# A change to a kernel

A Trainium2 kernel in Tile. Each change is traced through the code before it is run; then its result is given, and at the end why.

## The inputs

From the reference program:

~~~python
D_MODEL = 1024
BATCH = 1
SEQ = 256
DEPTH = 2
CHUNK = 64
N_MIXERS = 2
N_CONV_LAYERS = (DEPTH + 1) // 2
N_MLA_LAYERS = DEPTH // 2
D_FF = 2816
FFN_RES_WEIGHT = 0.5
CONV_WIDTH = 31
N_HEADS = 8
QK_NOPE = 128
QK_ROPE = 64
V_HEAD = 128
Q_LORA = 512
KV_LORA = 256
ROPE_THETA = 10000.0
Q_BLOCK = 128
RMS_EPS = 1e-6
POS_OFFSET_MAX = 65536
kernel_name = "hybrid_conformer_conv_mla_macaron"
_drawn_inputs = setup_inputs
def setup_inputs(seed: int = 0) -> dict:
    key = jax.random.key(seed)
    ks = jax.random.split(key, 24)
    f32 = jnp.float32
    def w(k, shape, fan_in):
        return jax.random.normal(k, shape, f32) * (fan_in ** -0.5)
    def gain(k, shape):
        return 1.0 + 0.02 * jax.random.normal(k, shape, f32)
    x = jax.random.normal(ks[0], (BATCH, SEQ, D_MODEL), f32)
    offset = jax.random.randint(ks[1], (BATCH, 1), 0, POS_OFFSET_MAX, dtype=jnp.int32)
    positions = offset + jnp.arange(SEQ, dtype=jnp.int32)[None, :]
    return {
        "x": x,
        "positions": positions,
        "ffn_norm1": gain(ks[2], (DEPTH, D_MODEL)),
        "ffn1_w1": w(ks[3], (DEPTH, D_MODEL, D_FF), D_MODEL),
        "ffn1_w3": w(ks[4], (DEPTH, D_MODEL, D_FF), D_MODEL),
        "ffn1_w2": w(ks[5], (DEPTH, D_FF, D_MODEL), D_FF),
        "mix_norm": gain(ks[6], (DEPTH, D_MODEL)),
        "ffn_norm2": gain(ks[7], (DEPTH, D_MODEL)),
        "ffn2_w1": w(ks[8], (DEPTH, D_MODEL, D_FF), D_MODEL),
        "ffn2_w3": w(ks[9], (DEPTH, D_MODEL, D_FF), D_MODEL),
        "ffn2_w2": w(ks[10], (DEPTH, D_FF, D_MODEL), D_FF),
        "conv_w_pw1": w(ks[11], (N_CONV_LAYERS, D_MODEL, 2 * D_MODEL), D_MODEL),
        "conv_w_dw": w(ks[12], (N_CONV_LAYERS, CONV_WIDTH, D_MODEL), CONV_WIDTH),
        "conv_norm": gain(ks[13], (N_CONV_LAYERS, D_MODEL)),
        "conv_w_pw2": w(ks[14], (N_CONV_LAYERS, D_MODEL, D_MODEL), D_MODEL),
        "mla_w_a": w(ks[15], (N_MLA_LAYERS, D_MODEL, Q_LORA + KV_LORA + QK_ROPE), D_MODEL),
        "mla_q_norm": gain(ks[16], (N_MLA_LAYERS, Q_LORA)),
        "mla_kv_norm": gain(ks[17], (N_MLA_LAYERS, KV_LORA)),
        "mla_w_uq": w(ks[18], (N_MLA_LAYERS, Q_LORA, N_HEADS, QK_NOPE + QK_ROPE), Q_LORA),
        "mla_w_ukv": w(ks[19], (N_MLA_LAYERS, KV_LORA, N_HEADS, QK_NOPE + V_HEAD), KV_LORA),
        "mla_w_o": w(ks[20], (N_MLA_LAYERS, N_HEADS * V_HEAD, D_MODEL), N_HEADS * V_HEAD),
        "final_norm": gain(ks[21], (D_MODEL,)),
    }
def setup_inputs(seed=0):
    import zlib
    import numpy as np
    out = dict(_drawn_inputs(seed))
    spreads = {}
    factors = {'ffn_norm1': 4.755,
     'mix_norm': 4.206,
     'ffn_norm2': 5.764,
     'conv_norm': 3.963,
     'mla_q_norm': 8.0,
     'mla_kv_norm': 8.0,
     'final_norm': 2.762}
    for name, (base, spread) in spreads.items():
        noise = np.random.default_rng([zlib.crc32(name.encode()), seed]).standard_normal(out[name].shape)
        drawn = base * np.exp(spread * noise) if base else spread * noise
        out[name] = __import__('jax').numpy.asarray(drawn.astype(out[name].dtype))
    for name, factor in factors.items():
        out[name] = (out[name] * factor).astype(out[name].dtype)
    return out
~~~

## The kernel

This version passes the check below. Parts that the changes do not touch are left out, as marked.

~~~python
import math
from contextlib import ExitStack
import numpy as np
import concourse.bass as bass
import concourse.tile as tile
from concourse import mybir
from concourse.masks import make_identity
from concourse._compat import with_exitstack
F32 = mybir.dt.float32
F32R = mybir.dt.float32r
BF16 = mybir.dt.bfloat16
I32 = mybir.dt.int32
AF = mybir.ActivationFunctionType
ALU = mybir.AluOpType
AX = mybir.AxisListType
P = 128
D = 1024
S = 256
NT = S // P
KT = D // P
DFF = 2816
NF = DFF // P
HB = 2048
CHUNK = 64
TAPS = 31
PAD = TAPS - 1
H = 8
NOPE = 128
ROPE = 64
VH = 128
QL = 512
KVL = 256
THETA = 10000.0
EPS = 1e-6
RAW_BUFS = 4
W_BUFS = 4
WARM = 23
PIECES = 2
BEHIND = 6
FAST = (0, 2, 4, 6, 8)
CONV_DVE = ((0, 0, 22, 0), (0, 0, 31, 1), (2, 0, 31, 2), (3, 22, 31, 2), (5, 0, 31, 2), (7, 0, 25, None))
CONV_POOL = ((0, 22, 31, 0), (1, 0, 31, 0), (1, 0, 31, 1), (3, 0, 22, 2), (6, 0, 25, None))
CONV_PE = ((6, 25, 31), (7, 25, 31))
CONV_FIRST = (0, 1)
CONV_LAST = (6, 7)
CONV_QUAD = 4
PH = 4
QO = 9
QT = S // PH
CONV_ORDER = (0, 2, 1, 3, 4, 5, 6, 7)
CONV_PLAIN = 4
SCALE = float((NOPE + ROPE) ** -0.5)
GCOL = {}
# ... lines 54 to 58 left out
NG = _n
def _parts(x, n, bits):
    out = []
    for _ in range(n):
        e = math.frexp(x)[1] - bits
        p = math.floor(x * 2.0 ** -e) * 2.0 ** e
        out.append(p)
        x -= p
    return out + [x]
@with_exitstack
def trunk(ctx: ExitStack, tc: tile.TileContext, x, xt, pos, invf, gains, gfin, wdw, wq,
          f1w13, f1w2, f2w13, f2w2, cw1, cw2, wa, wuq, wukv, wo, out):
    nc = tc.nc
    const = ctx.enter_context(tc.tile_pool(name="const", bufs=1))
    rawp = ctx.enter_context(tc.tile_pool(name="raw", bufs=RAW_BUFS))
    wp = ctx.enter_context(tc.tile_pool(name="w", bufs=W_BUFS))
    xp = ctx.enter_context(tc.tile_pool(name="x", bufs=1))
    tmp = ctx.enter_context(tc.tile_pool(name="tmp", bufs=2))
    small = ctx.enter_context(tc.tile_pool(name="small", bufs=4))
    dram = ctx.enter_context(tc.tile_pool(name="dram", bufs=1, space=bass.MemoryType.DRAM))
    ps = ctx.enter_context(tc.tile_pool(name="ps", bufs=1, space=bass.MemoryType.PSUM))
    n_uid = [0]
    def uid(s):
        n_uid[0] += 1
        return f"{s}_{n_uid[0]}"
    BANKS = {"A": 4, "B": 3, "C": 1}
    def bank(tag, name):
        return ps.tile([P, 512], F32, tag=tag, name=uid(name), bufs=BANKS[tag])
# ... lines 87 to 108 left out
    def order(ins, first):
        tc.add_manual_dep(ins.ins, first.name, mybir.DependencyInfo(
            mybir.DependencyClass.NoSync, mybir.DependencyReason.DATA), reason="order")
    def behind(ins):
        for first in ahead_of.get(ins.ins.engine, [])[-BEHIND:]:
            order(ins, first)
    def load(src, pieces=1):
        if isinstance(src, tuple) and src[0] == "fast":
            return load_fast(src[1])
        if isinstance(src, tuple):
            raw = rawp.tile([P, HB], F32, tag="raw", name=uid("raw"))
# ... lines 120 to 122 left out
        raw = rawp.tile([P, HB], F32, tag="raw", name=uid("raw"))
        hi = wp.tile([P, HB], F32R, tag="hi", name=uid("hi"))
        lo = wp.tile([P, HB], F32R, tag="lo", name=uid("lo"))
# ... lines 126 to 134 left out
    def load_fast(src):
        raw = rawp.tile([P, HB], F32, tag="raw", name=uid("raw"))
        sums = rawp.tile([P, HB], F32, tag="raw", name=uid("sums"))
# ... lines 138 to 144 left out
        for x, cols in ((raw, ((0, 512), (1024, 2048))), (sums, ((0, 1024), (1024, 2048)))):
            hi = wp.tile([P, HB], F32R, tag="hi", name=uid("hi"))
            lo = wp.tile([P, HB], F32R, tag="lo", name=uid("lo"))
# ... lines 148 to 152 left out
    def urgent(f):
        def g(*args, **kw):
            traced = nc.cur_bb.bb.instructions
            n = len(traced)
            with tc.high_priority():
                r = f(*args, **kw)
            last = {ins.engine: ins for ins in traced[n:]}
            for engine, ins in last.items():
                ahead_of.setdefault(engine, []).append(ins)
            return r
        return g
    def slots(b):
        return 2 if isinstance(blocks[b], tuple) and blocks[b][0] == "fast" else 1
    def load_ahead(ahead=W_BUFS - 2):
        b = n_used[0]
        while b < len(blocks) and slots(b) <= ahead:
            ahead -= slots(b)
            b += 1
        load_to(b)
    def load_to(last):
        while len(loaded) < last:
            loaded.append(load(blocks[len(loaded)], PIECES))
    def weights(n=1, more=True, ahead=W_BUFS - 2):
        out = []
        for _ in range(n):
            n_used[0] += 1
            if more:
                load_ahead(ahead)
            else:
                load_ahead(0)
            out.append(loaded[n_used[0] - 1])
        return out
    G = const.tile([P, NG], F32, name="G")
    h = [const.tile([P, D], F32, name=f"h{tb}") for tb in range(NT)]
    nc.scalar.dma_start(G, gains)
    xraw = rawp.tile([P, HB], F32, tag="raw", name="xraw")
    xk = xraw.rearrange("p (k t) -> p k t", t=S)
    nc.scalar.dma_start(xk[:, 1:2], xt[:, 1:2])
    first_raw = [rawp.tile([P, HB], F32, tag="raw", name=uid("raw")) for _ in range(2)]
    first_dma = []
    def fetch(to, src):
        dma = nc.sync.dma_start(to, src)
        if first_dma:
            order(dma, first_dma[-1].ins)
        first_dma.append(dma)
# ... lines 198 to 205 left out
    ident = const.tile([P, P], F32, name="ident")
    make_identity(nc, ident)
    neghalf = const.tile([P, 1], F32, name="neghalf")
    nc.gpsimd.memset(neghalf, -0.5)
    nc.scalar.activation(const.tile([P, 1], F32, name="silu"), neghalf, AF.Silu)
    still = const.tile([P, 256], BF16, name="still")
    nc.vector.memset(still, 0.0)
    def keep_warm(n, tag="C", after=None):
        b = bank(tag, "warm")
        for _ in range(n):
            mm = nc.tensor.matmul(b[:, :256], still[:, :P], still, start=True, stop=True)
            if after is not None:
                order(mm, after.ins)
    keep_warm(WARM)
    def mm3(o, ah, al, bh, bl, start, stop, after=()):
        mm = nc.tensor.matmul(o, ah, bl, start=start, stop=False)
        for a in after:
            order(mm, a.ins)
        nc.tensor.matmul(o, ah, bh, start=False, stop=False)
        return nc.tensor.matmul(o, al, bh, start=False, stop=stop)
    def some(o, kinds, ah, al, bh, bl, start, stop):
        for n, kind in enumerate(kinds):
            mm = nc.tensor.matmul(o, al if kind == "x" else ah, bl if kind == "l" else bh,
                                  start=start and n == 0, stop=stop and n == len(kinds) - 1)
        return mm
    def tbs(tb):
        return slice(tb * P, (tb + 1) * P)
    def rstd(src, n, name, scale_in=1.0):
        ss = small.tile([P, 2], F32, tag="ss", name=uid("ss"))
        for i in range(2):
            squares(ss, src, n, i, scale_in)
        return power(ss, n, name)
    def squares(ss, src, n, i, scale_in=1.0):
        nh = n // 2
        junk = tmp.tile([P, 512], F32, tag="s", name=uid("junk"))
        nc.scalar.activation(junk[:, :nh], src[:, i * nh:(i + 1) * nh], AF.Square, scale=scale_in,
                             accum_out=ss[:, i:i + 1])
    def power(ss, n, name):
        ms = small.tile([P, 2], F32, tag="ms", name=uid("ms"))
        nc.gpsimd.tensor_tensor(ms[:, 0:1], ss[:, 0:1], ss[:, 1:2], op=ALU.add)
        nc.gpsimd.tensor_scalar(ms[:, 1:2], ms[:, 0:1], 1.0 / n, EPS, op0=ALU.mult, op1=ALU.add)
        r = small.tile([P, 1], F32, tag="r", name=uid(name))
        nc.gpsimd.tensor_tensor(r, ms[:, 1:2], neghalf, op=ALU.pow)
        return r
    def transposed(src, q, n, after=(), turned=None):
        b = bank("B", "tp")
        for j in range(n):
            tp = nc.tensor.transpose(b[:, j * P:(j + 1) * P], src[:, (q + j) * P:(q + j + 1) * P], ident)
            if turned is not None:
                turned.append(tp)
            for a in after:
                order(tp, a.ins)
        return b
    @urgent
    def split_rows(src, q, n, gcol, dh, dl, tb, after=(), low_after=(), turned=None):
# ... lines 261 to 272 left out
    class Norm:
        def __init__(self, gname, half=False):
            self.col = GCOL[gname]
            self.half = half
            self.whole = False
            self.xh = xp.tile([P, KT, S], F32R, tag="Xh", name=uid("Xh"))
            self.xl = xp.tile([P, KT, S], F32R, tag="Xl", name=uid("Xl"))
            self.r = [None] * NT
            self.rh = [None] * NT
            self.turned = ()
            self.between = None
        def part(self, tb, q, after=(), low_after=()):
            split_rows(h[tb], 4 * q, 4, self.col, self.xh, self.xl, tb, after, low_after,
                       self.between if tb == 1 else None)
        @urgent
        def rms(self, tb):
            self.r[tb] = rstd(h[tb], D, "R")
            if self.half:
                r = small.tile([P, 1], F32, tag="rh", name=uid("rh"))
                nc.gpsimd.tensor_scalar(r, self.r[tb], 0.5, None, op0=ALU.mult)
                self.rh[tb] = r
        def early(self, i):
            if i == 1:
                self.part(0, 0)
            elif i == 2:
                self.part(0, 1)
                self.rms(0)
            elif i == 3:
                self.part(1, 0)
        def late(self):
            if not self.whole:
                self.part(1, 1)
                self.rms(1)
    @urgent
    def first_rows(X):
        act_last = dve_last = None
        for i in range(2):
            loaded.append((wp.tile([P, HB], F32R, tag="hi", name=uid("hi")),
                           wp.tile([P, HB], F32R, tag="lo", name=uid("lo"))))
# ... lines 312 to 331 left out
    class Plain:
        def __init__(self, gname, act):
            self.col = GCOL[gname]
            self.x = xp.tile([P, KT, S], F32, tag="Xh", name=uid("Xp"))
            self.ss = [small.tile([P, 2], F32, tag="ss", name=uid("ss")) for _ in range(NT)]
            self.turned = []
            self.dg = [xp.tile([P, P], F32, tag=f"dR{tb}", name=uid("dR")) for tb in range(NT)]
        @urgent
        def half(self, tb, i):
            squares(self.ss[tb], h[tb], D, i)
            if tb == 0 and i == 1:
                nc.scalar.activation(small.tile([P, 1], F32, tag="silu", name="sigm"), self.ss[0][:, 1:], AF.Sigmoid)
        @urgent
        def diagonal(self, tb):
            r = power(self.ss[tb], D, "R")
            nc.vector.tensor_scalar(self.dg[tb], ident, r, None, op0=ALU.mult)
        @urgent
        def turn(self, tb, q, after=()):
# ... lines 350 to 363 left out
        def early(self, i):
            self.half(i // 2, i % 2)
            if i % 2 == 1:
                self.diagonal(i // 2)
            if i == 2:
                for q in range(2):
                    self.turn(0, q)
        def late(self, after):
            for q in range(2):
                self.turn(1, q, after)
    class Final:
        def __init__(self, act):
            self.act = act
            self.gf = act.tile([P, D], F32, tag="gf", name="gf")
            nc.sync.dma_start(self.gf, gfin.partition_broadcast(P))
            self.e = [None] * NT
            self.n = [0] * NT
            self.y = {}
        def piece(self, tb, c):
            n = c.stop - c.start
            t = self.act.tile([P, 512], F32, tag="hg", name=uid("hg"), bufs=4)
            q = small.tile([P, 1], F32, tag="fq", name=uid("fq"))
            junk = tmp.tile([P, 512], F32, tag="s", name=uid("junk"))
# ... lines 387 to 390 left out
            if self.n[tb] < D:
                e = small.tile([P, 1], F32, tag="fe", name=uid("fe"))
# ... lines 393 to 395 left out
            r = small.tile([P, 1], F32, tag="r", name=uid("R"))
            m = small.tile([P, 1], F32, tag="ms", name=uid("ms"))
# ... lines 398 to 406 left out
    class Rows:
        def __init__(self, zh, zl, nk, last=False, sh=None, sl=None):
            self.zh, self.zl, self.nk, self.last = zh, zl, nk, last
            self.sh, self.sl = sh, sl
            self.o = {(tb, d): bank("A", "o") for tb in range(NT) for d in range(2)}
            self.begun = set()
            self.early = max(i for i in range(nk // 2 - 2) if sh is None or i not in FAST)
        def begin(self, key):
            first = key not in self.begun
            self.begun.add(key)
            return first
        def mm(self, part, i, tb, d, o, key, f1, o0=0, o1=512, after=()):
            hi, lo = part
            for j in range(2):
                f = 2 * i + j
                c = slice(j * D + d * 512 + o0, j * D + d * 512 + o1)
                mm3(o, self.zh[:, f, tbs(tb)], self.zl[:, f, tbs(tb)], hi[:, c], lo[:, c], self.begin(key),
                    f == f1 - 1, after)
        def block(self, i):
            part, = weights(1, True, W_BUFS - 1)
            for tb in range(NT):
                for d in range(2):
                    apart = self.last and (tb, d) == (1, 1)
                    self.mm(part, i, tb, d, self.o[tb, d], (tb, d), 2 * self.early + 2 if apart else self.nk)
# ... lines 431 to 447 left out
        def fold(self):
            p1, q6, p5, q7 = self.p
            left, right = slice(0, 512), slice(512, D)
            s1, w, z = (tmp.tile([P, 512], F32, tag="s", name=uid("fold")) for _ in range(3))
            v, y = (tmp.tile([P, 512], F32, tag="g", name=uid("fold")) for _ in range(2))
# ... lines 453 to 461 left out
        def finish(self, make_next, act):
            nb = self.nk // 2
            parts = weights(2)
            def add(tb, c, o):
                nc.vector.tensor_add(h[tb][:, c], o, h[tb][:, c])
            if self.last:
# ... lines 468 to 485 left out
    def ffn(X, make_next, beside=lambda: None):
        with tc.tile_pool(name=uid("ffn"), bufs=1) as act:
            return ffn_in(act, X, make_next, beside)
    def ffn_in(act, X, make_next, beside):
        Gh = act.tile([P, NF, S], F32R, tag="Gh", name=uid("Gh"))
        Gl = act.tile([P, NF, S], F32R, tag="Gl", name=uid("Gl"))
        Sh = act.tile([P, 3 * len(FAST), P], F32R, tag="Sh", name=uid("Sh"))
        Sl = act.tile([P, 3 * len(FAST), P], F32R, tag="Sl", name=uid("Sl"))
        first = {}
        def split(dh, dl, x):
            nc.scalar.copy(dh, x)
            nc.vector.tensor_sub(dl, x, dh.bitcast(F32))
        def combine(i, b0, b1):
            n = FAST.index(i)
            sx = act.tile([P, 4, P], F32, tag="sx", name=uid("sx"))
            v = sx.rearrange("p s (i q) -> p s i q", q=32)
            sub = lambda o, a, b: nc.gpsimd.tensor_tensor(o, a, b, op=ALU.subtract)
            sub(v[:, 3], b1[:, 0], b1[:, 1])
            sub(v[:, 0], b0[:, 0], v[:, 3])
            sub(v[:, 1], b1[:, 0], b0[:, 0])
            sub(v[:, 2], b0[:, 1], v[:, 0])
            split(Sh[:, 3 * n:3 * n + 3, :], Sl[:, 3 * n:3 * n + 3, :], sx[:, :3, :])
            split(Gh[:, 2 * i, tbs(1)], Gl[:, 2 * i, tbs(1)], sx[:, 3, :])
        def turn(c, tb, w, g):
            n = w // P
            t = act.tile([P, 512], F32, tag="gt", name=uid("gt"), bufs=2)
            nc.vector.transpose(t[:, :w], g[:, :w].rearrange("p (t j q) -> p j t q", t=n, q=32))
            d = dram.tile([P, w], F32, tag="gd", name=uid("gd"), bufs=4)
# ... lines 514 to 516 left out
            b = act.tile([P, 512], F32, tag="gb", name=uid("gb"), bufs=3)
# ... lines 518 to 528 left out
        for c in range(6):
# ... lines 530 to 567 left out
            for tb in range(NT):
                s = tmp.tile([P, 512], F32, tag="s", name=uid("s"))
                nc.scalar.activation(s[:, :w], u[0, tb][:, :w], AF.Silu, scale=X.r[tb])
                g = tmp.tile([P, 512], F32, tag="g", name=uid("g"))
                nc.vector.scalar_tensor_tensor(g[:, :w], u[0, tb][:, w:] if both else u[1, tb], X.rh[tb], s[:, :w],
                                               op0=ALU.mult, op1=ALU.mult)
                turn(c, tb, w, g)
        o = Rows(Gh, Gl, NF, make_next is Final, Sh, Sl)
        for i in range(NF // 2 - 2):
            (o.fast if i in FAST else o.block)(i)
            beside()
        return o.finish(make_next, act)
    def conv(X, make_next):
        with tc.tile_pool(name="conv", bufs=1) as act:
            return conv_in(act, X, make_next)
    def conv_in(act, X, make_next):
        ones = const.tile([P, P], F32, name="ones")
        nc.gpsimd.memset(ones, 1.0)
        V = act.tile([P, KT, PAD + S], F32, tag="V", name="V")
        nc.gpsimd.memset(V[:, :, :PAD], 0.0)
        Y = act.tile([P, KT, S], F32, tag="Y", name="Y")
        load_to(conv_block[3] + 1)
        WQ = act.tile([P, 4, QO, P], F32, tag="WQ", name="WQ")
        nc.sync.dma_start(WQ, wq)
        VQ = act.tile([P, 4, QO - 1 + QT], F32, tag="VQ", name="VQ")
        nc.gpsimd.memset(VQ[:, :, :QO - 1], 0.0)
        YQ = act.tile([P, PH, QT], F32, tag="YQ", name="YQ")
        acc = [bank(t, "acc") for t in "CB"]
        for a in acc:
            behind(nc.vector.memset(a, 0.0))
        def products(i, part, t, u, after=None):
            w = loaded[conv_block[i]]
            for k in range(KT):
                c = slice(k * 2 * P + part * P, k * 2 * P + (part + 1) * P)
                mm = nc.tensor.matmul(u[:, t], w[:, c], X.x[:, k, t], start=(k == 0), stop=(k == KT - 1))
                if after is not None:
                    order(mm, after.ins)
            return mm
        @urgent
        def glu(i, t, gate, u):
            n = t.stop - t.start
            sg = tmp.tile([P, 512], F32, tag="s", name=uid("sg"))
            nc.scalar.activation(sg[:, :n], gate[:, t], AF.Sigmoid)
            if i == CONV_QUAD:
                v = act.tile([P, PH, QT], F32, tag="vq", name="vq")
                by_phase = lambda a: a.rearrange("p (t f) -> p f t", f=PH)
                nc.vector.tensor_mul(v, by_phase(u[:, t]), by_phase(sg[:, :n]))
                d = dram.tile([P, S], F32, name="vqd")
                nc.sync.dma_start(d, v.rearrange("p f t -> p (f t)"))
                dv = d.rearrange("(g c) (f t) -> f c g t", c=32, t=QT)
                for f in range(PH):
                    nc.sync.dma_start(VQ[32 * f:32 * f + 32, :, QO - 1:], dv[f])
                return
            nc.vector.tensor_mul(V[:, i, PAD + t.start:PAD + t.stop], u[:, t], sg[:, :n])
        def quad(after):
            b = bank("A", "quad")
            for g in range(4):
                for o in range(QO):
                    mm = nc.tensor.matmul(b[:, g * QT:(g + 1) * QT], WQ[:, g, o, :],
                                          VQ[:, g, QO - 1 - o:QO - 1 - o + QT], start=(o == 0), stop=(o == QO - 1))
                    order(mm, after.ins)
            back(b)
            return mm
        @urgent
        def back(b):
            y = act.tile([P, S], F32, tag="vq", name="yq")
            nc.scalar.copy(y, b[:, :S])
            d = dram.tile([P, S], F32, name="yqd")
            nc.sync.dma_start(d, y)
            dv = d.rearrange("(f c) (g t) -> g c f t", c=32, t=QT)
            for g in range(4):
                nc.sync.dma_start(YQ[32 * g:32 * g + 32], dv[g])
        def made(k, t):
            if k != CONV_QUAD:
                return Y[:, k, t], lambda a: a
            return (YQ.rearrange("p f t -> p t f")[:, t.start // PH:t.stop // PH],
                    lambda a: a.rearrange("p (t f) -> p t f", f=PH))
        every = slice(0, S)
        steps = [(i, tbs(tb)) for tb in range(NT) for i in CONV_FIRST]
        steps += [(i, every) for i in range(KT) if i not in CONV_FIRST + CONV_LAST]
        steps += [(i, tbs(tb)) for tb in range(NT) for i in CONV_LAST]
        before = None
        for n, (i, t) in enumerate(steps):
            load_to(conv_block[min(i + 2, KT - 1)] + 1)
            gate, u = bank("A", "gate"), bank("A", "u")
            products(i, 1, t, gate, before)
            mm = products(i, 0, t, u)
            before = mm
            glu(i, t, gate, u)
            if n == 0:
                X.late((mm,))
            if i == CONV_LAST[0] - 1:
                before = quad(mm)
        last_product = before
        behind(nc.scalar.activation(small.tile([P, 1], F32, tag="silu", name="silu2"), neghalf, AF.Silu))
        load_to(conv_block[-4] + 1)
        n_used[0] = max(conv_block.values()) + 1
        part = {}
        odd = {}
        slot = [0]
        def taps_dve(k, j0, j1, t, after={}):
            slot[0] ^= 1
            c = slice(slot[0] * S, slot[0] * S + t.stop - t.start)
            out = Y[:, k, t]
            for j in range(j0, j1):
                v, w = V[:, k, j + t.start:j + t.stop], dw[:, k, j:j + 1]
                y = acc[(j - j0) % 2][:, c]
                if j - j0 < 2:
                    ins = nc.vector.tensor_scalar(y, v, w, None, op0=ALU.mult)
                else:
                    ins = nc.vector.scalar_tensor_tensor(out if j == j1 - 1 else y, v, w, y, op0=ALU.mult, op1=ALU.add)
                if j in after:
                    order(ins, after[j].ins)
                if j > j0:
                    order(ins, before.ins)
                before = ins
            nc.vector.tensor_add(out, acc[(j1 - j0) % 2][:, c], out)
        last_prod = [None]
        def taps_pool(k, j0, j1, t):
            if j1 - j0 < TAPS and k not in part:
                part[k] = act.tile([P, S], F32, name=uid("part"))
            if k not in odd:
                odd[k] = act.tile([P, S], F32, tag="odd", name=uid("odd"))
            y = [(part[k] if k in part else Y[:, k, :])[:, t], odd[k][:, t]]
            for j in range(j0, j1):
                v, w = V[:, k, j + t.start:j + t.stop], dw[:, k, j:j + 1]
                o = y[(j - j0) % 2]
                if j - j0 < 2:
                    nc.scalar.activation(o, v, AF.Copy, scale=w)
                else:
                    p = act.tile([P, S], F32, tag="prod", name=uid("prod"), bufs=6)
                    p = p[:, :t.stop - t.start]
                    last_prod[0] = nc.scalar.activation(p, v, AF.Copy, scale=w)
                    nc.gpsimd.tensor_tensor(o, o, p, op=ALU.add)
            nc.gpsimd.tensor_tensor(y[0], y[0], y[1], op=ALU.add)
        def taps_pe(t, done):
            b = bank("A", "y")
            y = {}
            for i, (k, j0, j1) in enumerate(CONV_PE):
                y[k] = b[:, i * P:(i + 1) * P]
                for j in range(j0, j1):
                    mm = nc.tensor.matmul(y[k], diag[k][:, j - j0, :], V[:, k, j + t.start:j + t.stop],
                                          start=(j == j0), stop=(j == j1 - 1))
                    done.append(mm)
            return y
        msb = {}
        sq = {}
        def square(k, t):
            if k not in sq:
                sq[k] = act.tile([P, S], F32, tag="sq", name=uid("sq"), bufs=4)
            y, view = made(k, t)
            return nc.scalar.activation(view(sq[k][:, t]), y, AF.Square)
        def total(k, tb):
            i = CONV_ORDER.index(k)
            if tb not in msb:
                msb[tb] = bank("B", "ms")
            return nc.tensor.matmul(msb[tb][:, :1], sq[k][:, tbs(tb)], ones[:, :1], start=(i == 0),
                                    stop=(i == KT - 1))
        Z = act.tile([P, KT, S], F32, tag="Z", name="Z")
        Zh = act.tile([P, KT - CONV_PLAIN, S], F32R, tag="Zh", name="Zh")
        Zl = act.tile([P, KT - CONV_PLAIN, S], F32R, tag="Zl", name="Zl")
# ... lines 729 to 732 left out
        def normed(tb, after=()):
            ms = small.tile([P, 1], F32, tag="msc", name=uid("msc"))
            on_dve = [nc.vector.tensor_scalar(ms, msb[tb][:, :1], 1.0 / D, EPS, op0=ALU.mult, op1=ALU.add)]
            rc = small.tile([P, 1], F32, tag="rc", name=uid("rc"))
            nc.gpsimd.tensor_tensor(rc, ms, neghalf, op=ALU.pow)
            dg = act.tile([P, P], F32, tag="dg", name=uid("dg"), bufs=2)
            nc.scalar.activation(dg, ident, AF.Copy, scale=rc)
            rb = bank("AC"[tb], "rb")
            brow[tb] = nc.tensor.matmul(rb[:, :P], ones, dg, start=True, stop=True)
            for a in after:
                order(brow[tb], a.ins)
            for k in rows_order:
                z = act.tile([P, P], F32, tag="z", name=uid("z"), bufs=6)
                y_, view = made(k, tbs(tb))
                zi = nc.vector.tensor_mul(view(z), y_, view(rb[:, :P]))
                g = G[:, g0 + k:g0 + k + 1]
                nc.scalar.activation(Z[:, k, tbs(tb)], z, AF.Silu, scale=g)
                if k < KT - CONV_PLAIN:
                    nc.scalar.activation(Zh[:, k, tbs(tb)], z, AF.Silu, scale=g)
                    nc.vector.tensor_sub(Zl[:, k, tbs(tb)], Z[:, k, tbs(tb)], Zh[:, k, tbs(tb)].bitcast(F32))
            return on_dve[0], zi
        halves = (tbs(0), tbs(1), every)
        for items, taps in ((CONV_DVE, taps_dve), (CONV_POOL, taps_pool)):
            for k, j0, j1, half in items:
                if half is not None:
                    taps(k, j0, j1, halves[half])
        for k, j0, j1, half in CONV_POOL:
            if half is not None and j1 - j0 < TAPS:
                t = halves[half]
                nc.vector.tensor_add(Y[:, k, t], Y[:, k, t], part[k][:, t])
        late = (CONV_QUAD, CONV_LAST[0] - 1)
        for k in CONV_ORDER:
            if k not in CONV_LAST + late:
                square(k, every)
        y, done = {}, {0: [], 1: []}
        sums = {}
        steps_of = {}
        def taps(tb):
            for items, f in ((CONV_DVE, taps_dve), (CONV_POOL, taps_pool)):
                for k, j0, j1, half in items:
                    if half is None:
                        f(k, j0, j1, tbs(tb), *([steps_of] if f is taps_dve else []))
        taps(0)
        for k in late:
            order(square(k, every), last_prod[0].ins)
        for k in CONV_ORDER:
            if k not in CONV_LAST:
                for i in range(NT):
                    order(total(k, i), last_product.ins)
        for tb in range(NT):
            y[tb] = taps_pe(tbs(tb), done[tb])
        def ends(tb, after, after_row):
            t = tbs(tb)
            @urgent
            def add():
                for k in CONV_LAST:
                    a = nc.vector.tensor_add(Y[:, k, t], y[tb][k], part[k][:, t] if k in part else Y[:, k, t])
                    square(k, t)
                for k in CONV_LAST:
                    sums[tb] = total(k, tb)
                    order(sums[tb], after.ins)
                return a
            a = add()
            ms, z = normed(tb, (after_row,))
            steps_of.update({0: a, 4: ms, 9: z})
        n = len(done[1])
        ends(0, done[1][n // 2 + 1], done[1][n * 3 // 4 + 1])
        taps(1)
        o = {}
        def mm(n, tb, d):
            f = rows_order[n]
            after = ()
            if (tb, d) == (0, 0):
                after = {4: [sums[1]], 6: [brow[1]]}[n] if n in (4, 6) else ()
            w = loaded[conv_block[-1 - f // 2]]
            c = slice(f % 2 * D + d * 512, f % 2 * D + d * 512 + 512)
            start, stop = n == 0, n == KT - 1
            if f >= KT - CONV_PLAIN:
                return nc.tensor.matmul(o[tb, d], Z[:, f, tbs(tb)], w[:, c], start=start, stop=stop)
            else:
                hi, lo = w
                return mm3(o[tb, d], Zh[:, f, tbs(tb)], Zl[:, f, tbs(tb)], hi[:, c], lo[:, c], start, stop, after)
        @urgent
        def add(tb, d):
            c = slice(d * 512, d * 512 + 512)
            nc.vector.tensor_add(h[tb][:, c], o[tb, d], h[tb][:, c])
        nxt = None
        for tb in range(NT):
# ... lines 821 to 840 left out
    def rope_tables():
        pi = const.tile([P, NT], I32, name="pi")
        fetch(pi, pos)
        fr = const.tile([P, 32], F32, name="fr")
        fetch(fr, invf)
        pf = const.tile([P, NT], F32, name="pf")
        nc.vector.tensor_copy(pf, pi)
        ang = const.tile([P, NT, 32], F32, name="ang")
        for tb in range(NT):
# ... lines 850 to 853 left out
        k = const.tile(shape, F32, name="turns")
        nc.vector.tensor_scalar(k, a, 1.0 / (2 * math.pi), magic, op0=ALU.mult, op1=ALU.add)
        nc.vector.tensor_scalar(k, k, -magic, None, op0=ALU.add)
        kh = const.tile(shape, F32, name="turns_h")
        nc.vector.tensor_scalar(kh, k, 1.0 / 2048, magic, op0=ALU.mult, op1=ALU.add)
        nc.vector.tensor_scalar(kh, kh, -magic, 2048.0, op0=ALU.add, op1=ALU.mult)
        kl = const.tile(shape, F32, name="turns_l")
        nc.vector.tensor_sub(kl, k, kh)
        r = const.tile(shape, F32, name="red")
# ... lines 863 to 868 left out
        ra = const.tile(shape, F32, name="red_abs")
# ... lines 870 to 872 left out
        cc = const.tile([P, NT, 2, 32], F32, name="cc")
        sn = const.tile([P, NT, 2, 32], F32, name="sn")
# ... lines 875 to 881 left out
    def rope(dst, src, n, cc, sn, tb):
        w = n * 64
        t1 = tmp.tile([P, 512], F32, tag="s", name=uid("rp1"))
        t2 = tmp.tile([P, 512], F32, tag="g", name=uid("rp2"))
        a = t1[:, :w].rearrange("p (n i f) -> p n i f", i=2, f=32)
        b = t2[:, :w].rearrange("p (n i f) -> p n i f", i=2, f=32)
        full = [P, n, 2, 32]
        nc.vector.tensor_tensor(a, src, cc[:, tb, :, :].unsqueeze(1).to_broadcast(full), op=ALU.mult)
        for i in range(2):
            nc.vector.tensor_tensor(b[:, :, i, :], src[:, :, 1 - i, :],
                                    sn[:, tb, i, :].unsqueeze(1).to_broadcast([P, n, 32]), op=ALU.mult)
        nc.vector.tensor_add(dst, t1[:, :w], t2[:, :w])
    def mla(X, make_next, cc, sn):
        with tc.tile_pool(name="mla", bufs=1) as act:
            return mla_in(act, X, make_next, cc, sn)
    def mla_in(act, X, make_next, cc, sn):
        R = X.r
        CQ = act.tile([P, H, S], F32R, tag="CQ", name="CQ")
        CQh, CQl = CQ[:, :4, :], CQ[:, 4:, :]
        CKh = act.tile([P, 2, S], F32R, tag="CKh", name="CKh")
        CKl = act.tile([P, 2, S], F32R, tag="CKl", name="CKl")
        KR = act.tile([P, 2, S], F32, tag="KR", name="KR")
        nc.gpsimd.memset(KR, 0.0)
        mq = const.tile([P, P], BF16, name="mq")
        nc.gpsimd.memset(mq, 0.0)
        nc.gpsimd.memset(mq[0:1, :CHUNK], 1.0)
        mk = const.tile([P, CHUNK], BF16, name="mk")
        nc.gpsimd.memset(mk, 0.0)
        nc.gpsimd.memset(mk[0:1, :], -1e30)
        def low(parts, w, tb):
            u = bank("A", "a")
            for a in range(2):
                hi, lo = parts[a]
                for j in range(4):
                    k = 4 * a + j
                    mm3(u[:, :w], X.xh[:, k, tbs(tb)], X.xl[:, k, tbs(tb)], hi[:, j * w:(j + 1) * w],
                        lo[:, j * w:(j + 1) * w], k == 0, k == KT - 1)
            return u
        @urgent
        def normed(u, n, tb):
            r2 = rstd(u[:, :n], n, "r2", scale_in=R[tb])
            rr = small.tile([P, 1], F32, tag="rr", name=uid("rr"))
            nc.gpsimd.tensor_tensor(rr, r2, R[tb], op=ALU.mult)
            cn = act.tile([P, n], F32, tag=f"cn{n}", name=uid("cn"), bufs=2)
            nc.vector.tensor_scalar(cn, u[:, :n], rr, None, op0=ALU.mult)
            return cn
        def key_rope(u, tb):
            kx = act.tile([P, 64], F32, tag="kx", name=uid("kx"), bufs=2)
            nc.vector.tensor_scalar(kx, u[:, KVL:KVL + ROPE], R[tb], None, op0=ALU.mult)
            kd = act.tile([P, 2, 64], F32, tag="kd", name=uid("kd"), bufs=2)
            for i in range(2):
                rope(kd[:, i, :], kx.rearrange("p (n i f) -> p n i f", n=1, i=2), 1, cc, sn, tb)
            return kd.rearrange("p i f -> p (i f)")
        parts = weights(2, False)
        cq, ck, kd = [], [], []
        for tb in range(NT):
# ... lines 938 to 943 left out
        for tb in range(NT):
# ... lines 945 to 948 left out
        QR = act.tile([P, 4, S], F32, tag="QR", name="QR")
        KN = xp.tile([P, H, S], F32, tag="Xh", name="KN")
        QN = xp.tile([P, H, S], F32, tag="Xl", name="QN")
        VV = act.tile([P, NT, H * VH], F32, tag="VV", name="VV")
        def nope(part, dst, nk, ch, cl, width, h0, heads):
            hi, lo = part
            for i in range(heads[0], heads[1], 2):
                b = bank("A", "nope")
                for e in range(2):
                    for k in range(nk):
                        c = slice(k * width + (i + e) * P, k * width + (i + e + 1) * P)
                        mm3(b[:, e * S:(e + 1) * S], hi[:, c], lo[:, c], ch[:, k, :], cl[:, k, :],
                            k == 0, k == nk - 1)
                nc.scalar.copy(dst[:, h0 + i:h0 + i + 2, :], b.rearrange("p (e t) -> p e t", t=S))
        (hi, lo), = weights()
        qr = []
        for tb in range(NT):
# ... lines 966 to 972 left out
            q = act.tile([P, 512], F32, tag="cn512", name=uid("qrope"), bufs=2)
            rope(q, u.rearrange("p (n i f) -> p n i f", i=2, f=32), H, cc, sn, tb)
            qr.append(q)
        part, = weights()
# ... lines 977 to 982 left out
        for tb in range(NT):
# ... lines 984 to 988 left out
        for tb in range(NT):
# ... lines 990 to 995 left out
        Oh = act.tile([P, H, S], F32R, tag="Oh", name="Oh")
        Ol = act.tile([P, H, S], F32R, tag="CQ", name="Ol")
        def scores(hd):
            b = bank("B", "sc")
            sc = {0: b[:, :P], 1: b[:, P:P + S]}
            for qb in range(NT):
                n = (qb + 1) * P
                nc.tensor.matmul(sc[qb], QN[:, hd, tbs(qb)], KN[:, hd, :n], start=True, stop=False)
                nc.tensor.matmul(sc[qb], QR[:, hd // 2, tbs(qb)], KR[:, hd % 2, :n], start=False, stop=False)
                nc.tensor.matmul(sc[qb][:, n - CHUNK:n], mq, mk, start=False, stop=True)
            return softmax(sc)
        @urgent
        def softmax(sc):
            nm = small.tile([P, NT], F32, tag="nm", name=uid("nm"))
            sm = small.tile([P, NT], F32, tag="sm", name=uid("sm"))
            pr = act.tile([P, 3 * P], F32, tag="pr", name=uid("pr"), bufs=3)
# ... lines 1012 to 1022 left out
        def probs(pr):
            b = transposed(pr, 0, 3)
            pt = act.tile([P, 3 * P], F32, tag="ptT", name=uid("ptT"), bufs=2)
            nc.scalar.copy(pt, b[:, :3 * P])
            return pt
        def values(hd, pt):
            b = bank("C", "pv")
            nc.tensor.matmul(b[:, :S], VV[:, 0, hd * VH:(hd + 1) * VH], pt[:, :S], start=True, stop=False)
            nc.tensor.matmul(b[:, P:S], VV[:, 1, hd * VH:(hd + 1) * VH], pt[:, S:], start=False, stop=True)
            nc.scalar.copy(Oh[:, hd, :], b[:, :S])
            nc.vector.tensor_sub(Ol[:, hd, :], b[:, :S], Oh[:, hd, :].bitcast(F32))
        pr, pt = {}, {}
        pr[0] = scores(0)
        part, = weights()
# ... lines 1037 to 1050 left out
    dw = const.tile([P, KT, TAPS], F32, name="dw")
    diag = {}
    apart = ExitStack()
    dpool = apart.enter_context(tc.tile_pool(name="diag", bufs=1))
    def diagonals():
        fetch(dw, wdw)
        for k, j0, j1 in CONV_PE:
            diag[k] = dpool.tile([P, j1 - j0, P], F32, name=f"diag{k}")
            for j in range(j0, j1):
                behind(nc.scalar.activation(diag[k][:, j - j0, :], ident, AF.Copy, scale=dw[:, k, j:j + 1]))
                yield
    todo = diagonals()
    def beside():
        for _ in range(4):
            next(todo, None)
    X = Norm("ffn1_0", half=True)
    first_rows(X)
    X.whole = True
    X = ffn(X, lambda act: Plain("mix_0", act), beside)
    for _ in todo:
        pass
    X = conv(X, lambda act: Norm("ffn2_0", half=True))
    apart.close()
    X = ffn(X, lambda act: Norm("ffn1_1", half=True))
    X = ffn(X, lambda act: Norm("mix_1"))
    cc, sn = rope_tables()
    X = mla(X, lambda act: Norm("ffn2_1", half=True), cc, sn)
# ... lines 1078 to 1082 left out
    def cols(w, width):
        k, n = w.shape
        return c(w.reshape(k // P, P, n // width, width).transpose(2, 1, 0, 3)).reshape(n // width, P, -1)
    def up(w1, w3):
        a = [cols(w[:, :2560], 512).reshape(5, P, 2, HB).transpose(0, 2, 1, 3).reshape(10, P, HB) for w in (w1, w3)]
        b = cols(np.concatenate([w1[:, 2560:], w3[:, 2560:]], axis=1), 512)
        b = b.reshape(1, P, 2, HB).transpose(2, 0, 1, 3)
        return np.stack([np.concatenate([a[i], b[i]]) for i in range(2)])
    def rows(w):
        k, n = w.shape
        return c(w.reshape(k // (2 * P), 2, P, n).transpose(0, 2, 1, 3)).reshape(k // (2 * P), P, 2 * n)
    def halves(w):
        k, n = w.shape
        return c(w.reshape(2, k // (2 * P), P, n).transpose(0, 2, 1, 3)).reshape(2, P, -1)
# ... lines 1097 to 1143 left out
def build(shapes):
    import concourse.bacc as _bacc
    nc = _bacc.Bacc("TRN2", target_bir_lowering=False, num_devices=1, dynamic_dma_scratch_size=1024)
    args = [nc.dram_tensor(f"in_{n}", s, mybir.dt.from_np(np.dtype(d)), kind="ExternalInput").ap()
            for n, s, d in shapes]
    out = nc.dram_tensor("out", (S, D), F32, kind="ExternalOutput").ap()
    with tile.TileContext(nc, schedule_with_timeline_sim=True) as tc:
        trunk(tc, *args, out)
    return nc
def kernel(**inputs):
    from concourse.bass_utils import run_bass_kernel_spmd as _run
    arrays = _layout(**{k: np.asarray(v) for k, v in inputs.items()})
    nc = build([(n, a.shape, a.dtype) for n, a in arrays.items()])
    r = _run(nc, [{f"in_{n}": a for n, a in arrays.items()}], core_ids=[0])
    return r.results[0]["out"].reshape(1, S, D)
~~~

## The check

Each version is built for the chip and then run in the instruction-level simulator with its race detector on. The run must end, and the outputs must be finite and agree with the reference within bounds. A version can fail by a data race, a semaphore race, a deadlock, NaN or inf, wrong values, a read of memory that it has not written, or a refusal by the build. The simulator fills memory that was never written with NaN and refuses most reads of bytes that still belong to an earlier tile. Tile gives a tile its slot at its first write; tiles of one tag take their slots in the order in which the code first writes them, while other ready work may be reordered; a deadlock over slots is found when the kernel is built.

## Change 1, to the kernel above

~~~diff
--- before.py
+++ after.py
@@ -38,9 +38,10 @@
 PIECES = 2
 BEHIND = 6
 FAST = (0, 2, 4, 6, 8)
-CONV_DVE = ((0, 0, 22, 0), (0, 0, 31, 1), (2, 0, 31, 2), (3, 22, 31, 2), (5, 0, 31, 2), (7, 0, 25, None))
-CONV_POOL = ((0, 22, 31, 0), (1, 0, 31, 0), (1, 0, 31, 1), (3, 0, 22, 2), (6, 0, 25, None))
-CONV_PE = ((6, 25, 31), (7, 25, 31))
+CONV_DVE = ((0, 0, 31, 0), (0, 0, 31, 1), (2, 0, 31, 2), (3, 22, 31, 2), (5, 0, 31, 2), (7, 0, 23, 0), (7, 0, 31, 1))
+CONV_POOL = ((1, 0, 31, 0), (1, 0, 31, 1), (3, 0, 22, 2), (6, 0, 25, 0), (7, 23, 31, 0), (6, 0, 25, 1))
+CONV_PE = ((6, 25, 31),)
+CONV_GATES = {2: {22: 4}, 5: {10: 6, 18: 7}}
 CONV_FIRST = (0, 1)
 CONV_LAST = (6, 7)
 CONV_QUAD = 4
@@ -592,9 +593,10 @@
         VQ = act.tile([P, 4, QO - 1 + QT], F32, tag="VQ", name="VQ")
         nc.gpsimd.memset(VQ[:, :, :QO - 1], 0.0)
         YQ = act.tile([P, PH, QT], F32, tag="YQ", name="YQ")
-        acc = [bank(t, "acc") for t in "CB"]
-        for a in acc:
-            behind(nc.vector.memset(a, 0.0))
+        both = bank("C", "acc")
+        behind(nc.vector.memset(both, 0.0))
+        acc = [both[:, :S], both[:, S:]]
+        ybank = bank("B", "y")
         def products(i, part, t, u, after=None):
             w = loaded[conv_block[i]]
             for k in range(KT):
@@ -603,6 +605,7 @@
                 if after is not None:
                     order(mm, after.ins)
             return mm
+        gated = {}
         @urgent
         def glu(i, t, gate, u):
             n = t.stop - t.start
@@ -611,14 +614,14 @@
             if i == CONV_QUAD:
                 v = act.tile([P, PH, QT], F32, tag="vq", name="vq")
                 by_phase = lambda a: a.rearrange("p (t f) -> p f t", f=PH)
-                nc.vector.tensor_mul(v, by_phase(u[:, t]), by_phase(sg[:, :n]))
+                gated[i, t.start] = nc.vector.tensor_mul(v, by_phase(u[:, t]), by_phase(sg[:, :n]))
                 d = dram.tile([P, S], F32, name="vqd")
                 nc.sync.dma_start(d, v.rearrange("p f t -> p (f t)"))
                 dv = d.rearrange("(g c) (f t) -> f c g t", c=32, t=QT)
                 for f in range(PH):
                     nc.sync.dma_start(VQ[32 * f:32 * f + 32, :, QO - 1:], dv[f])
                 return
-            nc.vector.tensor_mul(V[:, i, PAD + t.start:PAD + t.stop], u[:, t], sg[:, :n])
+            gated[i, t.start] = nc.vector.tensor_mul(V[:, i, PAD + t.start:PAD + t.stop], u[:, t], sg[:, :n])
         def quad(after):
             b = bank("A", "quad")
             for g in range(4):
@@ -637,6 +640,18 @@
             dv = d.rearrange("(f c) (g t) -> g c f t", c=32, t=QT)
             for g in range(4):
                 nc.sync.dma_start(YQ[32 * g:32 * g + 32], dv[g])
+        def taps_pe(t, done, after=None):
+            y = {}
+            for i, (k, j0, j1) in enumerate(CONV_PE):
+                y[k] = ybank[:, i * S + t.start:i * S + t.stop]
+                for j in range(j0, j1):
+                    mm = nc.tensor.matmul(y[k], diag[k][:, j - j0, :], V[:, k, j + t.start:j + t.stop],
+                                          start=(j == j0), stop=(j == j1 - 1))
+                    if after is not None:
+                        order(mm, after.ins)
+                    done.append(mm)
+            return y
+        y, done = {}, {0: [], 1: []}
         def made(k, t):
             if k != CONV_QUAD:
                 return Y[:, k, t], lambda a: a
@@ -656,18 +671,18 @@
             glu(i, t, gate, u)
             if n == 0:
                 X.late((mm,))
-            if i == CONV_LAST[0] - 1:
+            if (i, t.start) == (CONV_LAST[-1], 0):
                 before = quad(mm)
+                y[0] = taps_pe(tbs(0), done[0], before)
+                before = done[0][-1]
         last_product = before
         behind(nc.scalar.activation(small.tile([P, 1], F32, tag="silu", name="silu2"), neghalf, AF.Silu))
         load_to(conv_block[-4] + 1)
         n_used[0] = max(conv_block.values()) + 1
         part = {}
         odd = {}
-        slot = [0]
         def taps_dve(k, j0, j1, t, after={}):
-            slot[0] ^= 1
-            c = slice(slot[0] * S, slot[0] * S + t.stop - t.start)
+            c = slice(0, t.stop - t.start)
             out = Y[:, k, t]
             for j in range(j0, j1):
                 v, w = V[:, k, j + t.start:j + t.stop], dw[:, k, j:j + 1]
@@ -676,14 +691,16 @@
                     ins = nc.vector.tensor_scalar(y, v, w, None, op0=ALU.mult)
                 else:
                     ins = nc.vector.scalar_tensor_tensor(out if j == j1 - 1 else y, v, w, y, op0=ALU.mult, op1=ALU.add)
-                if j in after:
-                    order(ins, after[j].ins)
+                for a in [after[j]] if j in after else []:
+                    order(ins, a.ins)
+                if j in CONV_GATES.get(k, ()):
+                    order(ins, gated[CONV_GATES[k][j], 0].ins)
                 if j > j0:
                     order(ins, before.ins)
                 before = ins
             nc.vector.tensor_add(out, acc[(j1 - j0) % 2][:, c], out)
         last_prod = [None]
-        def taps_pool(k, j0, j1, t):
+        def taps_pool(k, j0, j1, t, after={}):
             if j1 - j0 < TAPS and k not in part:
                 part[k] = act.tile([P, S], F32, name=uid("part"))
             if k not in odd:
@@ -698,18 +715,10 @@
                     p = act.tile([P, S], F32, tag="prod", name=uid("prod"), bufs=6)
                     p = p[:, :t.stop - t.start]
                     last_prod[0] = nc.scalar.activation(p, v, AF.Copy, scale=w)
-                    nc.gpsimd.tensor_tensor(o, o, p, op=ALU.add)
+                    ins = nc.gpsimd.tensor_tensor(o, o, p, op=ALU.add)
+                    if "power" in after and j >= j0 + 6:
+                        order(ins, after["power"].ins)
             nc.gpsimd.tensor_tensor(y[0], y[0], y[1], op=ALU.add)
-        def taps_pe(t, done):
-            b = bank("A", "y")
-            y = {}
-            for i, (k, j0, j1) in enumerate(CONV_PE):
-                y[k] = b[:, i * P:(i + 1) * P]
-                for j in range(j0, j1):
-                    mm = nc.tensor.matmul(y[k], diag[k][:, j - j0, :], V[:, k, j + t.start:j + t.stop],
-                                          start=(j == j0), stop=(j == j1 - 1))
-                    done.append(mm)
-            return y
         msb = {}
         sq = {}
         def square(k, t):
@@ -734,7 +743,7 @@
             ms = small.tile([P, 1], F32, tag="msc", name=uid("msc"))
             on_dve = [nc.vector.tensor_scalar(ms, msb[tb][:, :1], 1.0 / D, EPS, op0=ALU.mult, op1=ALU.add)]
             rc = small.tile([P, 1], F32, tag="rc", name=uid("rc"))
-            nc.gpsimd.tensor_tensor(rc, ms, neghalf, op=ALU.pow)
+            power_ = nc.gpsimd.tensor_tensor(rc, ms, neghalf, op=ALU.pow)
             dg = act.tile([P, P], F32, tag="dg", name=uid("dg"), bufs=2)
             nc.scalar.activation(dg, ident, AF.Copy, scale=rc)
             rb = bank("AC"[tb], "rb")
@@ -750,28 +759,28 @@
                 if k < KT - CONV_PLAIN:
                     nc.scalar.activation(Zh[:, k, tbs(tb)], z, AF.Silu, scale=g)
                     nc.vector.tensor_sub(Zl[:, k, tbs(tb)], Z[:, k, tbs(tb)], Zh[:, k, tbs(tb)].bitcast(F32))
-            return on_dve[0], zi
+            return on_dve[0], power_, zi
         halves = (tbs(0), tbs(1), every)
         for items, taps in ((CONV_DVE, taps_dve), (CONV_POOL, taps_pool)):
             for k, j0, j1, half in items:
-                if half is not None:
+                if k not in CONV_LAST:
                     taps(k, j0, j1, halves[half])
         for k, j0, j1, half in CONV_POOL:
-            if half is not None and j1 - j0 < TAPS:
+            if k not in CONV_LAST and j1 - j0 < TAPS:
                 t = halves[half]
                 nc.vector.tensor_add(Y[:, k, t], Y[:, k, t], part[k][:, t])
         late = (CONV_QUAD, CONV_LAST[0] - 1)
         for k in CONV_ORDER:
             if k not in CONV_LAST + late:
                 square(k, every)
-        y, done = {}, {0: [], 1: []}
         sums = {}
         steps_of = {}
+        shared = [(k, half) for k, j0, j1, half in CONV_POOL if j1 - j0 < TAPS]
         def taps(tb):
             for items, f in ((CONV_DVE, taps_dve), (CONV_POOL, taps_pool)):
                 for k, j0, j1, half in items:
-                    if half is None:
-                        f(k, j0, j1, tbs(tb), *([steps_of] if f is taps_dve else []))
+                    if k in CONV_LAST and half == tb:
+                        f(k, j0, j1, tbs(tb), steps_of)
         taps(0)
         for k in late:
             order(square(k, every), last_prod[0].ins)
@@ -779,24 +788,27 @@
             if k not in CONV_LAST:
                 for i in range(NT):
                     order(total(k, i), last_product.ins)
-        for tb in range(NT):
-            y[tb] = taps_pe(tbs(tb), done[tb])
+        y[1] = taps_pe(tbs(1), done[1], last_product)
         def ends(tb, after, after_row):
             t = tbs(tb)
             @urgent
             def add():
                 for k in CONV_LAST:
-                    a = nc.vector.tensor_add(Y[:, k, t], y[tb][k], part[k][:, t] if k in part else Y[:, k, t])
+                    x = [y[tb][k]] if k in y[tb] else []
+                    x += [part[k][:, t]] if (k, tb) in shared else []
+                    x += [Y[:, k, t]] if any(i[0] == k for i in CONV_DVE) else []
+                    if len(x) > 1:
+                        a = nc.vector.tensor_add(Y[:, k, t], *x)
                     square(k, t)
                 for k in CONV_LAST:
                     sums[tb] = total(k, tb)
                     order(sums[tb], after.ins)
                 return a
             a = add()
-            ms, z = normed(tb, (after_row,))
-            steps_of.update({0: a, 4: ms, 9: z})
+            ms, pw, z = normed(tb, (after_row,))
+            steps_of.update({0: a, 4: ms, 9: z, "power": pw})
         n = len(done[1])
-        ends(0, done[1][n // 2 + 1], done[1][n * 3 // 4 + 1])
+        ends(0, done[1][1], done[1][n - 1])
         taps(1)
         o = {}
         def mm(n, tb, d):
~~~

### Trace

1. Hunks in order.
 - Tap tables: channel block 0 goes wholly to DVE. Block 7 is split at half 0 (`(7, 0, 23, 0)` on DVE, `(7, 23, 31, 0)` on Pool) and is whole on DVE at half 1. Block 6 has two Pool items. `CONV_PE` keeps only block 6. `CONV_GATES` is new.
 - `acc`: two halves of one bank of tag C; `ybank` on tag B.
 - `gated` records the glu multiplies.
 - `taps_pe` moves up, writes `ybank`, and takes an order edge.
 - `quad` moves to step (7, tb 0), followed by `taps_pe` for half 0.
 - `taps_dve`: `slot` goes; gates are added.
 - `taps_pool`: takes `after`; adds from `j0 + 6` are ordered after `"power"`. It touches `part`, `odd` and `prod`.
 - `normed` also returns the pow instruction.
 - Item selection now goes by `k not in CONV_LAST` and `half == tb`.
 - `ends` builds its operand list and stores `"power"`.

2. Tap coverage. Block 0: 0..30 at both halves on DVE. Block 1: Pool, both halves. Block 2 and block 5: DVE over `every`. Block 3: Pool 0..21, DVE 22..30, joined by the `part[3]` add. Block 6: Pool 0..24 at each half, PE 25..30. Block 7 half 0: DVE 0..22, Pool 23..30; half 1: DVE 0..30. Each tap is taken once. `diagonals` iterates `CONV_PE`, so `diag[6]` exists and nothing reads `diag[7]`.

3. Does one `acc` bank hold both accumulators? `both[:, :S]` and `both[:, S:]` are 256 fp32 each, together one 2 KiB bank. With 31 taps the last is index 30, parity 0: `out` takes product plus `acc[0]`, and the closing add reads `acc[31 % 2] = acc[1]`. With 23 taps the last index is 22, the same parity, and with 9 taps index 8. Successive items reuse columns on DVE; the Trainium skill warns that the Vector engine's DRAIN does not secure a same-engine read after write, but these are tracked tile accesses, for which Tile emits the semaphores. This holds.

4. Tag B has 3 banks: `ybank` plus `msb[0]` and `msb[1]` make 3, the count the old `acc` in B plus two `ms` banks gave. `ybank` takes its slot at the first matmul of `taps_pe` for half 0, after the product of step (7, tb 0). Tag C is held by `both` until the last DVE taps, and `normed(1)` wants C for `rb` after that, as data flow requires.

5. PE groups in `ybank`. Half 0 writes columns 0..127, half 1 columns 128..255. Could the second `start=True` break the first group? The skill's PSUM page says the flag clears bits over the bank, not data. Group 0 ends at `done[0][-1]`; the next gate products are ordered after it; `last_product` follows; half 1 is ordered after `last_product`. The groups do not overlap. Reads of `V[:, 6]` for half 0 reach column 30 + 128 = 158, exclusive, which glu(6, tb 0) has written.

6. Gates. `gated[4, 0]`, `gated[6, 0]` and `gated[7, 0]` are set in the step loop before any `taps_dve` call. Their sources are products that need no taps. No cycle arises here.

7. Operands in `ends`. tb 0: block 6 gets `y[0][6]` and `part[6]`; block 7 gets `part[7][:, 0:128]` and `Y[7]`. tb 1: block 6 gets `y[1][6]` and `part[6]`; block 7 has one operand and no add, with `Y[7]` already complete. `a` is set by block 6. Every operand has a writer, and PSUM supplies at most one tensor input.

8. Pool scratch. `odd[k] = act.tile([P, S], F32, tag="odd", ...)` lies in the pool `act`, opened with `bufs=1` and with no `bufs` override, so all `odd` tiles share one slot. `odd[k]` is kept in a dictionary and reused. Trips in trace order:
 - (1, half 0), (1, half 1): `odd[1]`, consecutive.
 - (3, both): `odd[3]`.
 - `taps(0)`: (6, half 0) makes `odd[6]` and writes columns 0..127; (7, half 0) makes `odd[7]`.
 - `taps(1)`: (6, half 1) finds `6 in odd` and uses `odd[6]` again, columns 128..255.

 In the old table block 6 was the only item left for `taps(0)` and `taps(1)`, so its uses were adjacent. Now `odd[7]` falls between two uses of `odd[6]`.

9. Does the slot pass to `odd[7]` in time? A tile's release depends on all its accessors. `odd[6]` is accessed in `taps(1)` by the `j = 1` activation, by the adds `nc.gpsimd.tensor_tensor(o, o, p, op=ALU.add)` at odd `j` up to 23, and by the closing add. So the first write of `odd[7]`, the activation at `j = 24`, must wait until those half 1 instructions are done.

10. Could half 1 of block 6 simply run early, as ready work? `V[:, 6]` is complete by then, so data alone would permit it. But `ends(0, ...)` precedes `taps(1)` and fills `steps_of` with `"power": pw`, and `taps(1)` passes `steps_of`. In (6, 0, 25, 1), every add with `j >= 6` gets `order(ins, after["power"].ins)`. For `j = 7, 9, ..., 23` the add's `o` is `odd[6]`. These adds cannot precede the pow of `normed(0)`.

11. What does that pow need? `rc` comes from `ms`, read from `msb[0]`; its group ends with `total(7, 0)`, which reads `sq[7][:, 0:128]`, written by `square(7, tbs(0))` from `Y[7]`. That `Y[7]` is written by the add of `part[7][:, 0:128]`. `part[7]` is finished by `nc.gpsimd.tensor_tensor(y[0], y[0], y[1], op=ALU.add)`, where `y[1]` is `odd[7]`. The chain closes: `odd[7]` first write, `part[7]`, `Y[7]`, square, total, pow, half 1 adds on `odd[6]`, release of `odd[6]`, `odd[7]` first write. High priority on `add` cannot break it, since every link is a data, order or slot dependency.

12. Remaining places. `part[7]` has its own uid name, and block 0 no longer makes one, so the count of `part` tiles stays at three (3, 6, 7). `prod` has 6 slots; the ungated adds at `j = 2..5` drain four of them, and pow does not need the rest of half 1's products. `sq` tiles for blocks 6 and 7 keep their old sharing pattern. Lines 821-840, which hold `ends(1)`, are left out; the cycle does not pass through them.

13. Weighing. PSUM sharing, tap coverage and gates close. The single `odd` slot and the `"power"` edge together form a cycle that no schedule avoids, and slot deadlocks are found when the kernel is built, before any value is computed. The forecast is a deadlock over the `odd` slot.

Verdict before the run: it deadlocks (chance of passing: 4 in 100).

### Result

The version deadlocked.

~~~text
DeadlockException: Deadlock detected!
Tile odd_418_2486 (needed by I-2488, InstActivation from kernel.py::713) is waiting for a slot of tag 'odd' of pool 'conv' (bufs=1); all of that tag's slots are held by odd_393_2412.
Tile prod_450_2635 (needed by I-2636, InstActivation from kernel.py::717) is waiting for a slot of tag 'prod' of pool 'conv' (bufs=6); all of that tag's slots are held by prod_420_2492, prod_422_2498, prod_424_2504, prod_447_2626, prod_448_2629, prod_449_2632.
Tile raw_513_2912 (needed by I-2915, InstDMACopy from kernel.py::130) is waiting for a slot of tag 'raw' of pool 'raw' (bufs=4); all of that tag's slots are held by raw_305_1987, raw_306_1989, raw_480_2737, raw_483_2745.
If the tiles on a line above must be live at the same time, raise bufs= for their tag or give some of them another tag.
  line 1168, in kernel: nc = build([(n, a.shape, a.dtype) for n, a in arrays.items()])
  line 1162, in build: with tile.TileContext(nc, schedule_with_timeline_sim=True) as tc:
~~~

## Trying a fix

Steps 8 to 11 found this fault: odd_418_2486 is `odd[7]`, and odd_393_2412 is `odd[6]`, kept for half 1 in the one `odd` slot. A tile per block and half ends that hold without more space; I-2636's `prod` wait and the `raw` wait are likely consequences.

~~~diff
--- before.py
+++ after.py
@@ -704,7 +704,7 @@
             if j1 - j0 < TAPS and k not in part:
                 part[k] = act.tile([P, S], F32, name=uid("part"))
-            if k not in odd:
-                odd[k] = act.tile([P, S], F32, tag="odd", name=uid("odd"))
-            y = [(part[k] if k in part else Y[:, k, :])[:, t], odd[k][:, t]]
+            if (k, t.start) not in odd:
+                odd[k, t.start] = act.tile([P, S], F32, tag="odd", name=uid("odd"))
+            y = [(part[k] if k in part else Y[:, k, :])[:, t], odd[k, t.start][:, t]]
             for j in range(j0, j1):
                 v, w = V[:, k, j + t.start:j + t.stop], dw[:, k, j:j + 1]
~~~

Each `odd` tile now ends with its own closing add, so the slot passes from block 6 half 0 to block 7 and then to block 6 half 1, and the pow needs only the first two. Six `prod` slots suffice, because block 7's products drain first. SBUF use is unchanged. Only written columns are read. The remaining risk is a fault the deadlock hid, in the shared PSUM bank or the left-out lines 821 to 840. Chance of passing: 83 in 100.

The patched version passed the check.

The pass confirms that `odd` alone held up the build: the `prod` and `raw` waits went with it, and nothing it hid failed the check; the patched version was not run on a chip. The patch cures the fault and keeps every line of the change. It gives up some overlap: block 6's odd-index taps at half 1 wait for block 7's closing add, and block 1's odd-index taps at half 1 wait for the closing add of its half 0. A second `odd` slot is another place to mend.

## Why change 1 failed

The deciding rule is that a slot passes on only after all accessors of its tile; it comes from Tile's release rule and the message. Before the change, block 6 was the only Pool item left to `taps(0)` and `taps(1)`, so no other `odd` tile fell between its two halves, and no `"power"` edge existed.

On a chip. The build stops while the instructions are being ordered, so no program exists and nothing reaches a chip.

The trace in hindsight. The forecast was right, by the real cause. Step 8 found the shared slot and the interleaved block 7; steps 9 to 11 closed the cycle. Recounted: `odd[7]` is first written at `j = 24`, the gated adds on `odd[6]` run over odd `j` from 7 to 23, and the `part` tiles are 3, 6, 7. Step 12 kept `prod` out of the cause; the message lists it as blocked too, but as a consequence. The pass of the patched version settles in the checker the doubts on PSUM sharing, tap coverage and gates. Step 12 alone touched left-out lines, and the cycle does not use them.

To carry over. When a change puts the first write of a new tile between two uses of an older tile of the same tag, list that tag's tiles in first-write order and count its slots. If the newer tile must take the older one's slot, check whether any chain of data, order or slot dependencies makes the older tile's last use depend on the newer tile.
